# A change to a kernel

A Trainium2 kernel in raw Bass. Each change is traced through the code before it is run; then its result is given, and at the end why.

## The inputs

From the reference program:

~~~python
D_MODEL = 1024
BATCH = 1
SEQ = 256
DEPTH = 1
HEAD_DIM = 64
SB_HEADS = 8
SB_WIDTH = SB_HEADS * HEAD_DIM
RG_BLOCKS = 4
RG_BLOCK_DIM = 64
RG_WIDTH = RG_BLOCKS * RG_BLOCK_DIM
CA_HEADS = 4
CA_WIDTH = CA_HEADS * HEAD_DIM
D_MIX = SB_WIDTH + RG_WIDTH + CA_WIDTH
D_IN = 3 * SB_WIDTH + 2 * RG_WIDTH + CA_WIDTH
IN_SPLITS = (SB_WIDTH, 2 * SB_WIDTH, 3 * SB_WIDTH, 3 * SB_WIDTH + RG_WIDTH, 3 * SB_WIDTH + 2 * RG_WIDTH)
MEM_LEN = 256
CONV_WIDTH = 4
LRU_C = 8.0
SB_BLOCK = 128
N_EXPERTS = 64
TOP_K = 8
N_GROUPS = 8
TOPK_GROUPS = 4
D_EXPERT = 256
D_SHARED = 256
ROUTED_SCALE = 2.5
RMS_EPS = 1e-6
kernel_name = 'hybrid_stickbreak_rglru_memxattn_moe'
_drawn_inputs = setup_inputs
def setup_inputs(seed: int = 0) -> dict:
    key = jax.random.key(seed)
    ks = jax.random.split(key, 28)
    f = jnp.float32
    L = DEPTH
    def nrm(k, shape, fan_in):
        return jax.random.normal(k, shape, f) * fan_in ** -0.5
    def gain(k, shape):
        return 1.0 + 0.02 * jax.random.normal(k, shape, f)
    def small(k, shape):
        return 0.02 * jax.random.normal(k, shape, f)
    u = jax.random.uniform(ks[11], (L, RG_WIDTH), f, 0.9, 0.999)
    a0 = u ** (1.0 / LRU_C)
    lru_lambda = jnp.log(a0) - jnp.log1p(-a0)
    return {
        'x': jax.random.normal(ks[0], (BATCH, SEQ, D_MODEL), f),
        'mem': jax.random.normal(ks[1], (BATCH, MEM_LEN, D_MODEL), f),
        'norm_mix_g': gain(ks[2], (L, D_MODEL)),
        'norm_mem_g': gain(ks[3], (L, D_MODEL)),
        'w_in': nrm(ks[4], (L, D_MODEL, D_IN), D_MODEL),
        'conv_w': nrm(ks[5], (L, CONV_WIDTH, RG_WIDTH), CONV_WIDTH),
        'conv_b': small(ks[6], (L, RG_WIDTH)),
        'w_rgate': nrm(ks[7], (L, RG_BLOCKS, RG_BLOCK_DIM, RG_BLOCK_DIM), RG_BLOCK_DIM),
        'b_rgate': small(ks[8], (L, RG_WIDTH)),
        'w_igate': nrm(ks[9], (L, RG_BLOCKS, RG_BLOCK_DIM, RG_BLOCK_DIM), RG_BLOCK_DIM),
        'b_igate': small(ks[10], (L, RG_WIDTH)),
        'lru_lambda': lru_lambda,
        'w_mem_kv': nrm(ks[12], (L, D_MODEL, 2 * CA_WIDTH), D_MODEL),
        'q_norm_g': gain(ks[13], (L, HEAD_DIM)),
        'k_norm_g': gain(ks[14], (L, HEAD_DIM)),
        'g_out_sb': gain(ks[15], (L, SB_WIDTH)),
        'g_out_rg': gain(ks[16], (L, RG_WIDTH)),
        'g_out_ca': gain(ks[17], (L, CA_WIDTH)),
        'w_out': nrm(ks[18], (L, D_MIX, D_MODEL), D_MIX),
        'norm_ffn_g': gain(ks[19], (L, D_MODEL)),
        'w_router': nrm(ks[20], (L, D_MODEL, N_EXPERTS), D_MODEL),
        'router_bias': 0.01 * jax.random.normal(ks[21], (L, N_EXPERTS), f),
        'w_gate_e': nrm(ks[22], (L, N_EXPERTS, D_MODEL, D_EXPERT), D_MODEL),
        'w_up_e': nrm(ks[23], (L, N_EXPERTS, D_MODEL, D_EXPERT), D_MODEL),
        'w_down_e': nrm(ks[24], (L, N_EXPERTS, D_EXPERT, D_MODEL), D_EXPERT),
        'w_gate_sh': nrm(ks[25], (L, D_MODEL, D_SHARED), D_MODEL),
        'w_up_sh': nrm(ks[26], (L, D_MODEL, D_SHARED), D_MODEL),
        'w_down_sh': nrm(ks[27], (L, D_SHARED, D_MODEL), D_SHARED),
    }
def setup_inputs(seed=0):
    import zlib
    import numpy as np
    out = dict(_drawn_inputs(seed))
    spreads = {}
    factors = {'b_rgate': 3.591, 'b_igate': 2.779}
    for name, (base, spread) in spreads.items():
        noise = np.random.default_rng([zlib.crc32(name.encode()), seed]).standard_normal(out[name].shape)
        drawn = base * np.exp(spread * noise) if base else spread * noise
        out[name] = __import__('jax').numpy.asarray(drawn.astype(out[name].dtype))
    for name, factor in factors.items():
        out[name] = (out[name] * factor).astype(out[name].dtype)
    return out
~~~

## The kernel

This version passes the check below. Parts that the changes do not touch are left out, as marked.

~~~python
import concourse.bass as bass
from concourse import mybir
from contextlib import ExitStack
def hybrid_decoder_layer(
    nc: bass.Bass,
    x, x_t, mem, mem_t, vec_t, w_qk, w_v, w_rest, w_mem, wg_t, w_out, w_router, router_bias,
    w_gate_e, w_up_e, w_down_e, w_gate_sh, w_up_sh, w_down_sh, out,
):
    F32, F32R, BF16, I32 = mybir.dt.float32, mybir.dt.float32r, mybir.dt.bfloat16, mybir.dt.int32
    ALU = mybir.AluOpType
    ACT = mybir.ActivationFunctionType
    AX = mybir.AxisListType
    P = 128
    _, SEQ, D = x.shape
    NT = SEQ // P
    KD = D // P
    HD = 64
    SB, RG, CA = 512, 256, 256
    SB_HEADS, CA_HEADS = SB // HD, CA // HD
    NE, GROUPS, DE = w_router.shape[2], 8, w_gate_e.shape[3]
    EG = NE // GROUPS
    KH = DE // P
    SLOTS = 64
    FIXED, HALF, TABLE = 6, 30, 8
    STEPS, SHARED_AT = KD // 2, 18
    EPS = 1e-6
    HUGE = 3.0e38
    SCALE = HD ** -0.5
    CELLS = 18
    WARM_UP = 4
    class Group:
        def __init__(self, width, v, experts):
            self.width, self.v, self.experts, self.n = width, v, experts, P // width
            self.tile = None
# ... lines 35 to 51 left out
    NG, NV = len(groups), len(rank_of)
# ... lines 53 to 71 left out
    KB = 1024
# ... lines 73 to 79 left out
    def at(name, offset, shape, dt=F32):
        return nc.alloc_sbuf_tensor_at(name, shape, dt, offset=offset)
    class Space:
        def __init__(self, offset):
            self.offset = offset
        def __call__(self, name, shape, dt=F32):
            t = at(name, self.offset, shape, dt)
            n = 1
            for s in shape[1:]:
                n *= s
            self.offset += (n * (2 if dt == BF16 else 4) + 31) // 32 * 32
            return t
# ... lines 92 to 128 left out
    NZ = 3 * P
# ... lines 130 to 166 left out
    gate_T = rt("gate_T", [NE, SEQ])
    posv = rt("posv", [P, NT, NV])
    gatesv = rt("gatesv", [P, NT, NV, 2], F32R)
    perm = rt("perm", [NE, NV])
    ids = rt("ids", [1, NV], I32)
    assert rt.offset <= o_O + 12 * KB + 2080 + 6 * KB
    rt = Space(o_O + 12 * KB + 2080 + 8 * KB)
# ... lines 174 to 176 left out
    S = [rt(f"S{b}", [P, SEQ], F32R) for b in range(2)]
# ... lines 178 to 185 left out
    vec = r("vec", [P, 50])
    rank_row = at("rank_row", r.offset, [NE, NV])
    key = at("key", r.offset + 4 * NE, [NE, NE])
    above = at("above", r.offset + 8 * NE, [NE, NE])
# ... lines 190 to 213 left out
    before = r("before", [P, NE])
# ... lines 215 to 218 left out
    MIX, MEM, GOUT, CW, CB, BR, BI, LAM, QN, KN, GF = 0, 8, 16, 24, 32, 34, 36, 38, 40, 41, 42
    with ExitStack() as ctx:
        ps = ctx.enter_context(nc.psum_tensor("ps", [P, 8, 512], F32))
        U, T, Y, ACC = 0, 1, (2, 3), (4, 5, 6, 7)
        (
# ... lines 224 to 228 left out
            x2T_dve, split_act, rt_ps, score_act, route_dve, count_ps, cnt_dve,
            pick_dve, order_pool, perm_dve, perm_ps, ids_dve, gateT_ps, gateT_act, gatev_ps, split_dve, gather_ps, xg_act, xg_dve, gu_ps,
            sg_act, h_dve, hT_ps, hTs_dve, pt_ps, S_act, gslot_dve, y_ps, yhi_act, ylo_dve,
            ov_pick_dve, ov_gather_ps, ov_xg_act, ov_xg_dve, ov_pt_ps, ov_S_act, ov_gslot_dve, ov_gu_ps,
# ... lines 233 to 235 left out
        ) = [ctx.enter_context(nc.semaphore(name)) for name in """
# ... lines 237 to 240 left out
            score_act route_dve count_ps cnt_dve
            pick_dve order_pool perm_dve perm_ps ids_dve gateT_ps gateT_act gatev_ps split_dve gather_ps xg_act xg_dve gu_ps sg_act h_dve hT_ps hTs_dve pt_ps S_act gslot_dve y_ps             yhi_act ylo_dve ov_pick_dve ov_gather_ps ov_xg_act ov_xg_dve ov_pt_ps ov_S_act
            ov_gslot_dve ov_gu_ps ov_sg_act ov_h_dve ov_hT_ps ov_hTs_dve ov_y_ps ov_yhi_act ov_ylo_dve
            item_dve room_dve caps_dve item_ps extra_dve last_ps out_act out_dve stored tail_loaded residual_ps act_chain dve_chain pool_chain rg_dve ca_ss_dve
            ca_rt_act ca_rs_dve gates_dve ahi_act alo_dve whi_act wlo_dve yg_act ysum_pool g_rt_act
        """.split()]
        wA_loaded = [ctx.enter_context(nc.semaphore(f"wA_loaded{n}")) for n in range(8)]
        wR_loaded = [ctx.enter_context(nc.semaphore(f"wR_loaded{g}")) for g in range(3)]
        cell_loaded = [ctx.enter_context(nc.semaphore(f"cell_loaded{i}")) for i in range(CELLS)]
# ... lines 250 to 265 left out
        SUMS = (26, 33, 34)
        projections = [(g, t, half) for gs, ts in (((0,), (0, 1)), ((1, 2), (0,)), ((1, 2), (1,)))
                       for g in gs for t in ts for half in range(2)]
        ACT_K, DVE_K = [0, 1, 4, 5], [2, 3, 6, 7]
        def freed(eng, n):
            count = owner[:n + 1].count(owner[n])
            eng.wait_ge(unit_act if owner[n] == "act" else unit_dve, count)
        def wait_loaded(eng, part, e):
            eng.wait_ge(cell_loaded[cell_of[part, e]], 16 * fill_of[part, e])
# ... lines 275 to 282 left out
        def picks_built(c):
            return sum(NT * len(pick_parts[i]) for i in range(c + 1))
        def gates_summed(g):
            return sum(m.n for m in groups[:g.index + 1])
        def copied(eng, c, step):
            if c == 0:
                eng.wait_ge(xg_act, 2 * (step + 1))
            elif step % 2 == 0:
                eng.wait_ge(xg_act, 2 * (STEPS + 2 * (c - 1) + step // 2 + 1))
            else:
                eng.wait_ge(xg_dve, 2 * (c - 1) + step // 2 + 1)
        def load_cell(sp, part, e, src):
            i = cell_of[part, e]
            sp.dma_start((cell_d if part == "down" else cell_gu)[i][:], src).then_inc(cell_loaded[i], 16)
        def wait_cell(sp, part, e):
            held, _, at_group = taken_from[part, e]
            sp.wait_ge(y_ps if held == "down" else gu_ps, 2 * at_group + (1 if held == "gate" else 2))
        @block.sync
        def _(sp):
# ... lines 302 to 314 left out
            def expert(w, e, k):
                return w[0, e].rearrange("(p k) n -> p k n", k=k)
            def ranked(w, e, k):
                return w[0, bass.ds(e, 1)].rearrange("o (p k) n -> p (o k) n", k=k)
# ... lines 319 to 321 left out
            def load_fixed(part, e):
                load_cell(sp, part, e, expert(experts_of[part], e - 1, rows_of[part]))
            def load_shared(part):
                load_cell(sp, part, 0, shared_of[part][0].rearrange("(p k) n -> p k n", k=rows_of[part]))
# ... lines 326 to 355 left out
            for part, e in loads[CELLS:]:
                if e > FIXED and part == "gate" and e == min(g.experts[0] for g in groups if e in g.experts):
                    sp.wait_ge(ids_dve, 1)
                    n = next(g.n for g in groups if e in g.experts)
                    first, chosen = e, [nc.sync.value_load(ids[0:1, e + i - FIXED - 1:e + i - FIXED], min_val=0, max_val=NE - 1)
# ... lines 361 to 373 left out
            def store(n):
                for half in range(2):
                    c = slice(half * 512, (half + 1) * 512)
                    for t, sem in ((0, out_act), (1, out_dve)):
                        sp.wait_ge(sem, 2 * n + half + 1)
                        sp.dma_start(out[0, t * P:(t + 1) * P, c], x1[:, t, c]).then_inc(stored, 16)
                sp.wait_ge(stored, 64 * (n + 1))
# ... lines 381 to 397 left out
        def _(pool):
            chain = [0]
            def link(ins):
                chain[0] += 1
                ins.then_inc(pool_chain, 1)
                pool.wait_ge(pool_chain, chain[0])
            def diagonal(t, value_off, cmp, lo, n):
                return pool.affine_select(out=t, in_=t, compare_op=cmp, fill=value_off, base=lo, pattern=[[-1, n]],
                                          channel_multiplier=1)
# ... lines 407 to 440 left out
            def count_up(t, n, first, by_column, by_row):
                link(pool.iota(t, pattern=[[by_column, n]], base=first, channel_multiplier=by_row,
                               allow_small_or_imprecise_dtypes=True))
# ... lines 444 to 447 left out
            at_v = 0
            while at_v < NV:
                n = 1
                while at_v + n < NV and rank_of[at_v + n] == rank_of[at_v] + n:
                    n += 1
                count_up(rank_row[:, at_v:at_v + n], n, rank_of[at_v], 1, 0)
# ... lines 454 to 468 left out
            def link(ins):
                chain[0] += 1
                ins.then_inc(act_chain, 1)
                act.wait_ge(act_chain, chain[0])
            def squares(src, col, n0):
                for t in range(NT):
                    if n0 + t:
                        act.wait_ge(ssq_act, n0 + t)
                    nc.scalar.activation(ca_sq[:].rearrange("p a t c -> p (a t c)"), src[:, t, :], ACT.Square,
                                         accum_out=stat[:, col + t:col + t + 1]).then_inc(ssq_act, 1)
            def root(col, n):
                act.wait_ge(xn_dve, n)
                nc.scalar.activation(stat[:, col + 2:col + 4], stat[:, col + 2:col + 4], ACT.Sqrt).then_inc(std_act, 1)
# ... lines 482 to 489 left out
            def row():
                act.wait_ge(row_ps, 1)
                nc.scalar.copy(rstd_row[:], ps[:, 4, 0:SEQ]).then_inc(row_act, 1)
# ... lines 493 to 508 left out
            def split_a(i):
                if i:
                    act.wait_ge(unit_ps, 8)
                    act.wait_ge(memT_loaded, 16)
                    for k in range(KD):
                        nc.scalar.mul(memT_hi[:, k, :], memT_in[:, k, :], vec[:, MEM + k:MEM + k + 1]).then_inc(ahi_act, 1)
                else:
                    act.wait_ge(xT_act, KD // 2)
                    act.wait_ge(xT_dve, KD // 2)
                    nc.scalar.copy(hT_hi[:], hT[:]).then_inc(ahi_act, 1)
            def split_w(i):
                act.wait_ge((wV_loaded, kv_loaded)[i // 2], 16)
                c = slice(i % 2 * 4, i % 2 * 4 + 4)
                nc.scalar.copy((wV_hi, w_kv_hi)[i // 2][:, c, :], (wV, w_kv)[i // 2][:, c, :]).then_inc(whi_act, 1)
# ... lines 523 to 526 left out
            def square_and_gain(k):
                nc.scalar.activation(y_sq[:, k, :], yT[:, k, :], ACT.Square).then_inc(ysq_act, 1)
                nc.scalar.mul(yT[:, k, :], yT[:, k, :], vec[:, GOUT + k:GOUT + k + 1]).then_inc(yg_act, 1)
# ... lines 530 to 593 left out
            def high_part(t):
                act.wait_ge(xn_dve, 6 + 2 * t)
                nc.scalar.mul(xhi[:, t].rearrange("p k q -> p (k q)"), x1[:, t, :], stat[:, 2 + t:3 + t]).then_inc(split_act, 1)
# ... lines 597 to 612 left out
            def evac_rows(c, step):
                for k in (2 * step, 2 * step + 1):
                    nc.scalar.mul(xg[c % 2][:, k, :], ps[:, Y[step % 2], k % 2 * 2 * P:(k % 2 + 1) * 2 * P],
                                  vec[:, GF + k:GF + k + 1]).then_inc(xg_act, 1)
# ... lines 617 to 648 left out
            def result(half, n_last):
                act.wait_ge(last_ps, n_last)
                c = slice(half * 512, (half + 1) * 512)
                nc.scalar.copy(x1[:, 0, c], ps[:, ACC[half], :]).then_inc(out_act, 1)
# ... lines 653 to 666 left out
        def _(dve):
            chain = [0]
            def link(ins):
                chain[0] += 1
                ins.then_inc(dve_chain, 1)
                dve.wait_ge(dve_chain, chain[0])
            def mean_eps(col, n_ssq):
                dve.wait_ge(ssq_act, n_ssq)
                nc.vector.tensor_scalar(stat[:, col + 2:col + 4], stat[:, col:col + 2], 1.0 / D, EPS, ALU.mult,
                                        ALU.add).then_inc(xn_dve, 1)
            def inverse(col, n_std):
                dve.wait_ge(std_act, n_std)
                nc.vector.reciprocal(stat[:, col + 2:col + 4], stat[:, col + 2:col + 4]).then_inc(xn_dve, 1)
# ... lines 680 to 727 left out
            def split_a(i):
                if i:
                    for k in range(KD):
                        dve.wait_ge(ahi_act, 2 + k)
                        nc.vector.scalar_tensor_tensor(memT_lo[:, k, :], memT_in[:, k, :], vec[:, MEM + k:MEM + k + 1],
                                                       memT_hi[:, k, :].bitcast(F32), ALU.mult, ALU.subtract).then_inc(alo_dve, 1)
                else:
                    dve.wait_ge(ahi_act, 1)
                    nc.vector.tensor_tensor(hT_lo[:], hT[:], hT_hi[:].bitcast(F32), ALU.subtract).then_inc(alo_dve, 1)
            def split_w(i):
                dve.wait_ge(whi_act, i + 1)
                c = slice(i % 2 * 4, i % 2 * 4 + 4)
                nc.vector.tensor_tensor((wV_lo, w_kv_lo)[i // 2][:, c, :], (wV, w_kv)[i // 2][:, c, :],
                                        (wV_hi, w_kv_hi)[i // 2][:, c, :].bitcast(F32), ALU.subtract).then_inc(wlo_dve, 1)
# ... lines 742 to 762 left out
            def gelu_argument():
                freed(dve, 16)
                freed(dve, 17)
                link(nc.vector.tensor_tensor(rg_g[:], gate[:], gate[:], ALU.mult))
                link(nc.vector.tensor_scalar(rg_g[:], rg_g[:], 0.044715, 1.0, ALU.mult, ALU.add))
                nc.vector.tensor_tensor(rg_g[:], rg_g[:], gate[:], ALU.mult).then_inc(gelu_dve, 1)
# ... lines 769 to 817 left out
            def ca_max(h):
                dve.wait_ge(unit_ps, 23 + h)
                link(nc.vector.reduce_max(mx[:, :, h], ps[:, (22 + h) % 4, :].rearrange("p (t m) -> p t m", t=NT), AX.X))
                nc.vector.tensor_scalar(mx[:, :, h], mx[:, :, h], -SCALE, None, ALU.mult).then_inc(camax_dve, 1)
            def ca_norm(h):
                b = h % 2
                freed(dve, 22 + h)
                sums = stat[:, 8 + 2 * b:10 + 2 * b]
                link(nc.vector.reciprocal(sums, sums))
                for t in range(NT):
                    nc.vector.tensor_scalar(ca_p[b][:, t, :], ca_p[b][:, t, :], stat[:, 8 + 2 * b + t:9 + 2 * b + t],
                                            None, ALU.mult).then_inc(cap_dve, 1)
            def ca_evac(h):
                dve.wait_ge(unit_ps, 28 + h)
                if h == 2:
                    dve.wait_ge(oca_ps, 1)
                if h == 3:
                    dve.wait_ge(unit_ps, 32)
                nc.vector.tensor_copy(ca_pT[h % 2][:], ps[:, (27 + h) % 4, :].rearrange("p (m q) -> p m q", m=2)).then_inc(unit_dve, 1)
            def ca_result(j):
                dve.wait_ge(unit_ps, 32 + j)
                nc.vector.tensor_copy(yT[:, 6 + j, :], ps[:, (31 + j) % 4, 0:SEQ]).then_inc(oca_dve, 1)
            def mean_square(g, width):
                dve.wait_ge(unit_ps, SUMS[g] + 1)
                nc.vector.tensor_scalar(g_rs[:, g, :], ps[:, SUMS[g] % 4, 0:NT], 1.0 / width, EPS, ALU.mult,
                                        ALU.add).then_inc(unit_dve, 1)
            def residual(u):
                g, t, half = projections[u]
                if t == 0 and half == 0:
                    dve.wait_ge(g_rt_act, g + 1)
                    link(nc.vector.reciprocal(g_rs[:, g, :], g_rs[:, g, :]))
                dve.wait_ge(wo_ps, u + 1)
                if g:
                    dve.wait_ge(x1_dve, projections.index((g - 1, t, half)) + 1)
                c = slice(half * 512, (half + 1) * 512)
                nc.vector.scalar_tensor_tensor(x1[:, t, c], ps[:, ACC[2 * t + half], :], g_rs[:, g, t:t + 1], x1[:, t, c],
                                               ALU.mult, ALU.add).then_inc(x1_dve, 1)
# ... lines 855 to 884 left out
            residual(4)
            mean_square(2, CA)
            for u in range(5, 8):
                residual(u)
            def x1_mean(t):
                dve.wait_ge(ssq_act, 5 + t)
                nc.vector.tensor_scalar(stat[:, 2 + t:3 + t], stat[:, t:t + 1], 1.0 / D, EPS, ALU.mult, ALU.add).then_inc(xn_dve, 1)
            def x1_rstd(t):
                dve.wait_ge(std_act, 3 + t)
                nc.vector.reciprocal(stat[:, 2 + t:3 + t], stat[:, 2 + t:3 + t]).then_inc(xn_dve, 1)
            def evac_x2T(t, half):
                dve.wait_ge(x2T_ps, 2 * t + half + 1)
                c = GF + 4 * half
                nc.vector.tensor_tensor(xn2T[:, 4 * half:4 * half + 4, t * P:(t + 1) * P],
                                        ps[:, 2 * t + half, :].rearrange("p (k q) -> p k q", k=4),
                                        vec[:, c:c + 4].unsqueeze(2).to_broadcast([P, 4, P]), ALU.mult).then_inc(x2T_dve, 1)
            def low_part(t):
                dve.wait_ge(split_act, t + 1)
                nc.vector.scalar_tensor_tensor(xlo[:, t].rearrange("p k q -> p (k q)"), x1[:, t, :], stat[:, 2 + t:3 + t],
                                               xhi[:, t].rearrange("p k q -> p (k q)").bitcast(F32), ALU.mult,
                                               ALU.subtract).then_inc(split_dve, 1)
            def route():
                def for_both_tiles(op):
                    for t in range(NT):
                        op(t).then_inc(dve_chain, 1)
                    chain[0] += NT
                    dve.wait_ge(dve_chain, chain[0])
                dve.wait_ge(score_act, NT)
                link(nc.vector.tensor_tensor(choice[:], score[:], rbias[:].unsqueeze(1).to_broadcast([P, NT, NE]), ALU.add))
                for g in range(GROUPS):
                    for t in range(NT):
                        nc.vector.max(top8[:, t, g, :], choice[:, t, g * EG:(g + 1) * EG]).then_inc(dve_chain, 1)
                chain[0] += GROUPS * NT
                dve.wait_ge(dve_chain, chain[0])
                link(nc.vector.tensor_tensor(grp[:, :, 0:GROUPS], top8[:, :, :, 0], top8[:, :, :, 1], ALU.add))
                for_both_tiles(lambda t: nc.vector.max(gtop[:, t, :], grp[:, t, :]))
                for_both_tiles(lambda t: nc.vector.match_replace(grep[:, t, :], gtop[:, t, :], grp[:, t, :], -HUGE))
                link(nc.vector.tensor_tensor(grep[:, :, 0:GROUPS], grep[:, :, 0:GROUPS], grp[:, :, 0:GROUPS], ALU.is_equal))
                for_both_tiles(lambda t: nc.vector.scalar_tensor_tensor(
                    cand[:, t, :].rearrange("p (g e) -> p g e", g=GROUPS),
                    grep[:, t, 0:GROUPS].unsqueeze(2).to_broadcast([P, GROUPS, EG]), -HUGE,
                    choice[:, t, :].rearrange("p (g e) -> p g e", g=GROUPS), ALU.mult, ALU.add))
                for_both_tiles(lambda t: nc.vector.max(gtop[:, t, :], cand[:, t, :]))
                for_both_tiles(lambda t: nc.vector.match_replace(repl[:, t, :], gtop[:, t, :], cand[:, t, :], HUGE))
                nc.vector.tensor_scalar(picked[:], repl[:], HUGE, None, ALU.is_equal).then_inc(route_dve, 1)
            x1_mean(0)
            residual(8)
            x1_rstd(0)
            residual(9)
            residual(10)
            residual(11)
            evac_x2T(0, 0)
            evac_x2T(0, 1)
            x1_mean(1)
            evac_x2T(1, 0)
            x1_rstd(1)
            evac_x2T(1, 1)
            low_part(0)
            dve.wait_ge(rb_loaded, 16)
            dve.wait_ge(consts, 3)
            link(nc.vector.memset(grp[:, :, 12:16], -HUGE))
            route()
            dve.wait_ge(route_dve, 1)
            link(nc.vector.tensor_scalar(repl[:], repl[:], HUGE, None, ALU.is_equal))
            low_part(1)
            dve.wait_ge(count_ps, 1)
            link(nc.vector.scalar_tensor_tensor(posm[:], ps[:, T, 0:NT * NE].rearrange("p (t e) -> p t e", t=NT), 1.0,
                                                repl[:], ALU.add, ALU.mult))
            def build_pick(c):
                for column, v, width, n, tile in pick_parts[c]:
                    if tile == 0:
                        link(nc.vector.tensor_copy(one_gate[:, 0:1], ones[:, 0:1]))
                        link(nc.vector.tensor_scalar(one_gate[:, 1:2], ones[:, 0:1], 0.0, None, ALU.mult))
                    for t in range(NT):
                        if tile is not None:
                            nc.vector.tensor_scalar(pick[c % 2][:, t, column:column + P], ident[:], float(t == tile), None,
                                                    ALU.mult).then_inc(pick_dve, 1)
                            continue
                        src = posm[:, t, v:v + n] if v < FIXED else posv[:, t, v - FIXED:v - FIXED + n]
                        nc.vector.tensor_tensor(
                            pick[c % 2][:, t, column:column + n * width].rearrange("p (e s) -> p e s", s=width),
                            iota1[:, 0:width].unsqueeze(1).to_broadcast([P, n, width]),
                            src.unsqueeze(2).to_broadcast([P, n, width]), ALU.is_equal).then_inc(pick_dve, 1)
            build_pick(0)
            dve.wait_ge(order_pool, 1)
            CNT, CNT_COL = NT * NE, 3 * NE + SEQ
            nc.vector.tensor_scalar(pos_T[:], ps[0:NE, T, 3 * NE:3 * NE + SEQ], 513.0, None, ALU.add).then_inc(perm_dve, 1)
            nc.vector.tensor_copy(cnt[:], ps[:, T, CNT:CNT + NE]).then_inc(cnt_dve, 1)
            link(nc.vector.scalar_tensor_tensor(key_col[:], ps[0:NE, T, CNT_COL:CNT_COL + 1], 64.0, bcol[:], ALU.mult, ALU.add))
            dve.wait_ge(cnt_dve, 1)
            link(nc.vector.scalar_tensor_tensor(key[:], cnt[0:NE, :], 64.0, brow[0:NE, :], ALU.mult, ALU.add))
            link(nc.vector.tensor_scalar(above[:], key[:], key_col[:], None, ALU.is_gt))
            link(nc.vector.reduce_sum(rank[:], above[:], AX.X))
            nc.vector.tensor_scalar(perm[:], rank_row[:], rank[:], None, ALU.is_equal).then_inc(perm_dve, 1)
            link(nc.vector.tensor_tensor(gatew[:], repl[:], score[:], ALU.mult))
            link(nc.vector.reduce_sum(stat[:, 4:6], gatew[:], AX.X))
            dve.wait_ge(perm_ps, 1)
            nc.vector.tensor_copy(ids[:], ps[0:1, T, 2 * P:2 * P + NV]).then_inc(ids_dve, 1)
            link(nc.vector.tensor_scalar(stat[:, 4:6], stat[:, 4:6], 1e-20, None, ALU.add))
            link(nc.vector.reciprocal(stat[:, 4:6], stat[:, 4:6]))
            for t in range(NT):
                link(nc.vector.tensor_scalar(gatew[:, t, :], gatew[:, t, :], stat[:, 4 + t:5 + t], 2.5, ALU.mult, ALU.mult))
            def split_gates(dst, src):
                link(nc.vector.tensor_copy(dst[:, :, :, 0:1], src))
                nc.vector.tensor_tensor(dst[:, :, :, 1:2], src, dst[:, :, :, 0:1].bitcast(F32),
                                        ALU.subtract).then_inc(gates_dve, 1)
            split_gates(gates2, gatew[:].unsqueeze(3))
            dve.wait_ge(perm_ps, 2)
            link(nc.vector.tensor_copy(posv[:], ps[:, T, 0:NT * NV].rearrange("p (t v) -> p t v", t=NT)))
            dve.sem_inc(ids_dve, 1)
            build_pick(1)
            def room_left():
                link(nc.vector.tensor_scalar(room[:, 0:1], rank[:], float(HALF), float(SLOTS // 2), ALU.is_lt, ALU.mult))
                for limit, cmp, more in ((2.0, ALU.is_lt, SLOTS), (float(NE - FIXED), ALU.is_ge, SLOTS // 2)):
                    link(nc.vector.tensor_scalar(room[:, 1:2], rank[:], limit, float(more), cmp, ALU.mult))
                    link(nc.vector.tensor_tensor(room[:, 0:1], room[:, 0:1], room[:, 1:2], ALU.add))
                link(nc.vector.tensor_scalar(room[:, 0:1], room[:, 0:1], float(SLOTS // 2), None, ALU.add))
                nc.vector.tensor_scalar(above[:], ident[0:NE, 0:NE], room[:, 0:1], None, ALU.mult).then_inc(room_dve, 1)
            def list_extra():
                link(nc.vector.tensor_tensor(cnt[:], cnt[:], caps[:], ALU.subtract))
                link(nc.vector.tensor_scalar(blk[:], cnt[:], 0.0, None, ALU.is_gt))
                for more in (1, 2, 3):
                    link(nc.vector.scalar_tensor_tensor(blk[:], cnt[:], float(more * SLOTS), blk[:], ALU.is_gt, ALU.add))
                link(nc.vector.tensor_tensor_scan(end[:], blk[:], before[:], 0.0, ALU.add, ALU.add))
                link(nc.vector.tensor_scalar(before[:], end[:], row[:], None, ALU.is_le))
                link(nc.vector.reduce_sum(item[:, 0:1], before[:], AX.X))
                link(nc.vector.tensor_tensor(blk[:], blk[:], before[:], ALU.mult))
                link(nc.vector.reduce_sum(item[:, 1:2], blk[:], AX.X))
                link(nc.vector.tensor_scalar(item[:, 2:3], item[:, 0:1], float(NE), float(SEQ), ALU.is_ge, ALU.mult))
                link(nc.vector.tensor_scalar(item[:, 3:4], item[:, 0:1], 1.0, None, ALU.add))
                link(nc.vector.tensor_scalar(before[:], iota1[:, 0:NE], item[:, 3:4], None, ALU.is_equal))
                link(nc.vector.tensor_tensor(before[:], before[:], caps[:], ALU.mult))
                link(nc.vector.reduce_sum(item[:, 3:4], before[:], AX.X))
                link(nc.vector.tensor_tensor(item[:, 1:2], row[:], item[:, 1:2], ALU.subtract))
                link(nc.vector.tensor_scalar(item[:, 1:2], item[:, 1:2], float(SLOTS), item[:, 3:4], ALU.mult, ALU.add))
                link(nc.vector.tensor_scalar(item[:, 1:2], item[:, 1:2], float(SEQ), item[:, 2:3], ALU.min, ALU.max))
                link(nc.vector.tensor_scalar(item[:, 0:1], item[:, 0:1], float(NE - 1), None, ALU.min))
                nc.vector.tensor_copy(item[:, 3:4], item[:, 1:2]).then_inc(item_dve, 1)
                link(nc.vector.tensor_scalar(end[:, 0:1], end[:, NE - 1:NE], 0.5, 0.25, ALU.mult, ALU.add))
                link(nc.vector.tensor_scalar(end[:, 0:1], end[:, 0:1], 8388608.0, None, ALU.add))
                link(nc.vector.tensor_scalar(end[:, 0:1], end[:, 0:1], -8388608.0, None, ALU.add))
                link(nc.vector.tensor_copy(n_extra[:], end[:, 0:1]))
            def slot_gates(dst, sem, n=2):
                for side in range(n):
                    rws = slice(side * P // n, (side + 1) * P // n)
                    nc.vector.reduce_sum(dst[rws], ps[rws, T, SEQ + 2 * side:SEQ + 2 * side + 2], AX.X).then_inc(sem, 1)
            def hidden(dst, sem):
                nc.vector.tensor_tensor(dst[:].rearrange("q k p -> q (k p)"), e_sg[:], ps[:, U, DE:2 * DE], ALU.mult).then_inc(sem, 1)
            def hidden_T(sem):
                nc.vector.tensor_copy(e_hT[:], ps[:, U, 0:2 * P].rearrange("p (k t) -> p k t", k=KH)).then_inc(sem, 1)
            def extra_pair(i):
                for side in range(2):
                    e = nc.vector.value_load(extra[0:1, bass.ds(2 * i + side, 1)], min_val=0, max_val=NE - 1)
                    first = nc.vector.value_load(extra[0:1, bass.ds(2 * i + (P + side), 1)], min_val=SLOTS // 2, max_val=SEQ)
                    for t in range(NT):
                        nc.vector.tensor_tensor(pick[0][:, t, side * SLOTS:(side + 1) * SLOTS], iota1[:, bass.ds(first, SLOTS)],
                                                posm[:, t, bass.ds(e, 1)].to_broadcast([P, SLOTS]),
                                                ALU.is_equal).then_inc(ov_pick_dve, 1)
                dve.wait_ge(ov_gather_ps, 2 * i + 2)
# ... lines 1044 to 1057 left out
            def group(g):
# ... lines 1059 to 1078 left out
                if g.index == 1:
                    dve.wait_ge(gatev_ps, 1)
                    split_gates(gatesv, ps[:, U, 0:NT * NV].rearrange("p (t v) -> p t v", t=NT).unsqueeze(3))
                    nc.vector.tensor_copy(caps[:], ps[:, U, 2 * P:2 * P + NE]).then_inc(caps_dve, 1)
                dve.wait_ge(gslot_dve, gates_summed(g))
# ... lines 1084 to 1091 left out
            def result(half, n_last):
                dve.wait_ge(last_ps, n_last)
                c = slice(half * 512, (half + 1) * 512)
                nc.vector.tensor_copy(x1[:, 1, c], ps[:, ACC[2 + half], :]).then_inc(out_dve, 1)
# ... lines 1096 to 1109 left out
        def _(pe):
# ... lines 1111 to 1221 left out
                    for h, o in pair:
                        mm(o, v_sb[:, 0, h * HD:(h + 1) * HD], wT[h % 2][:, 0:SEQ], start=True, stop=False)
                    for h, o in pair:
                        mm(o[:, P:SEQ], v_sb[:, 1, h * HD:(h + 1) * HD], wT[h % 2][:, SEQ:NZ], start=False,
                           stop=True).then_inc(o_ps, 1)
            def ca_out(h):
                if h == 0:
                    freed(pe, 12)
                    freed(pe, 13)
                freed(pe, 27 + h)
                n = 31 + h // 2
                o = ps[h % 2 * HD:(h % 2 + 1) * HD, n % 4, 0:SEQ]
                for m in range(2):
                    last = mm(o, v_ca[:, m, h * HD:(h + 1) * HD], ca_pT[h % 2][:, m, :], start=m == 0, stop=m == 1)
                last.then_inc(unit_ps if h % 2 else oca_ps, 1)
            def project(u, part=None):
                g, t, half = projections[u]
                if u == 0:
                    pe.wait_ge(wo_loaded, 16)
                if g:
                    pe.wait_ge(x1_dve, projections.index((g - 1, t, half)) + 1)
                chunks = ((0, 1, 2, 3), (4, 5), (6, 7))[g]
                for k in part or chunks:
                    if t == 0 and half == 0:
                        pe.wait_ge(yg_act, k + 1)
                    last = mm(ps[:, ACC[2 * t + half], :], yT[:, k, t * P:(t + 1) * P],
                              wo[:, k, half * 512:(half + 1) * 512], start=k == chunks[0], stop=k == chunks[-1])
                if k == chunks[-1]:
                    last.then_inc(wo_ps, 1)
            project(0, (0, 1, 2))
            for n in range(22, 26):
                unit(n)
            project(0, (3,))
            unit(26)
            project(1)
            unit(27)
            unit(28)
            project(2)
            unit(29)
            unit(30)
            ca_out(0)
            ca_out(1)
            project(3)
            ca_out(2)
            ca_out(3)
            unit(33)
            project(4)
            project(5)
            unit(34)
            for u in range(6, 11):
                project(u)
            pe.wait_ge(rt_loaded, 16)
            def transpose_x1(t):
                pe.wait_ge(x1_dve, 8 + 4 * t)
                for k in range(KD):
                    last = nc.tensor.transpose(ps[:, 2 * t + k // 4, k % 4 * P:(k % 4 + 1) * P], x1[:, t, k * P:(k + 1) * P], ident[:])
                    if k % 4 == 3:
                        last.then_inc(x2T_ps, 1)
            def router(t):
                pe.wait_ge(x2T_dve, 2 * t + 2)
                for k in range(KD):
                    last = mm(ps[:, 2 * t, 0:NE], xn2T[:, k, t * P:(t + 1) * P], w_rt[:, k, :],
                              start=k == 0, stop=k == KD - 1)
                last.then_inc(rt_ps, 1)
            def add_residual():
                for t in range(NT):
                    for half in range(2):
                        last = mm(ps[:, ACC[2 * t + half], :], ident[:], x1[:, t, half * 512:(half + 1) * 512],
                                  start=True, stop=False, skip_group_check=True)
                last.then_inc(residual_ps, 1)
            project(11)
            transpose_x1(0)
            transpose_x1(1)
            router(0)
            router(1)
            add_residual()
            pe.wait_ge(route_dve, 1)
            pe.wait_ge(order_pool, 1)
            pb = ps[:, T, :]
            mm(pb[:, 0:NE], upper[:], picked[:, 0, :], start=True, stop=True)
            mm(pb[:, NE:2 * NE], upper[:], picked[:, 1, :], start=True, stop=False)
            mm(pb[:, NE:2 * NE], ones_b[:], picked[:, 0, :], start=False, stop=True)
            mm(pb[:, 2 * NE:3 * NE], ones_b[:], picked[:, 0, :], start=True, stop=False)
            mm(pb[:, 2 * NE:3 * NE], ones_b[:], picked[:, 1, :], start=False, stop=True)
            pt = ps[0:NE, T, 3 * NE:3 * NE + SEQ + 1]
            mm(pt[:, 0:P], picked[:, 0, :], upper_off[:], start=True, stop=True)
            mm(pt[:, P:SEQ], picked[:, 1, :], upper_off[:], start=True, stop=False)
            mm(pt[:, P:SEQ], picked[:, 0, :], ones_b[:], start=False, stop=True)
            for t in range(NT):
                last = mm(pt[:, SEQ:SEQ + 1], picked[:, t, :], ones_b[:, 0:1], start=t == 0, stop=t == NT - 1)
            last.then_inc(count_ps, 1)
            def gather_step(c, step):
                for k in (2 * step, 2 * step + 1):
                    o = ps[:, Y[step % 2], k % 2 * 2 * P:(k % 2 + 1) * 2 * P]
                    for i, (part, t) in enumerate(((xhi, 0), (xhi, 1), (xlo, 0), (xlo, 1))):
                        last = mm(o, part[:, t, k, :], pick[c % 2][:, t, :], start=i == 0, stop=i == 3)
                last.then_inc(gather_ps, 1)
            def order_ids():
                pe.wait_ge(perm_dve, 2)
                pe.wait_ge(cnt_dve, 1)
                mm(ps[0:1, T, 2 * P:2 * P + NV], row[0:NE, :], perm[:], start=True, stop=True).then_inc(perm_ps, 1)
            def order_slots():
                pe.wait_ge(ids_dve, 1)
                for t in range(NT):
                    last = mm(ps[:, T, t * NV:(t + 1) * NV], pos_T[:, t * P:(t + 1) * P], perm[:], start=True, stop=True)
                last.then_inc(perm_ps, 1)
            pe.wait_ge(split_dve, 2)
            pe.wait_ge(pick_dve, picks_built(0))
            for step in range(STEPS):
                if step >= 2:
                    copied(pe, 0, step - 2)
                gather_step(0, step)
            order_ids()
            def gate_or_up(rows, part, cells, sem, chunk=None):
                w, cols = P // len(cells), slice(0, DE) if part == "gate" else slice(DE, 2 * DE)
                for k in range(KD):
                    if chunk is not None and k % 2 == 0:
                        copied(pe, chunk, k // 2)
                    for side, i in enumerate(cells):
                        last = mm(ps[side * w:(side + 1) * w, U, cols], rows(k, slice(side * w, (side + 1) * w)),
                                  cell_gu[i][:, k, :], start=k == 0, stop=k == KD - 1)
                last.then_inc(sem, 1)
            def hidden_T(h, sem):
                for kk in range(KH):
                    last = nc.tensor.transpose(ps[:, U, kk * P:(kk + 1) * P], h[:, kk, :], ident[:])
                last.then_inc(sem, 1)
            def slots_T(picks, gate_cols, n, sem):
                for t in range(NT):
                    nc.tensor.transpose(ps[:, T, t * P:(t + 1) * P], picks(t).bitcast(F32), ident[:])
                for t in range(NT):
                    last = mm(ps[:, T, SEQ:SEQ + 2 * n], picks(t), gate_cols(t), start=t == 0, stop=t == NT - 1)
                last.then_inc(sem, 1)
            def down(cells, sem, halves=range(2)):
                w = P // len(cells)
                for half in halves:
                    for kk in range(KH):
                        for side, n in enumerate(cells):
                            last = mm(ps[side * w:(side + 1) * w, Y[half], :], e_hT[:, kk, side * w:(side + 1) * w],
                                      cell_d[n][:, kk, half * 512:(half + 1) * 512], start=kk == 0, stop=kk == KH - 1)
                    last.then_inc(sem, 1)
            def scatter(to_token, sem=None, halves=range(2)):
                for half in halves:
                    for t in range(NT):
                        for i, y in enumerate((yhi, ylo)):
                            last = mm(ps[:, ACC[2 * t + half], :], to_token[:, t * P:(t + 1) * P],
                                      y[:, half * 512:(half + 1) * 512], start=False,
                                      stop=sem is not None and i == 1, skip_group_check=True)
                        if sem is not None:
                            last.then_inc(sem, 1)
            def extra_pair(i):
                pe.wait_ge(ov_pick_dve, 4 * i + 4)
                for k in range(KD):
                    for j, (part, t) in enumerate(((xhi, 0), (xhi, 1), (xlo, 0), (xlo, 1))):
                        last = mm(ps[:, Y[k // 4], k % 4 * P:(k % 4 + 1) * P], part[:, t, k, :], pick[0][:, t, 0:P],
                                  start=j == 0, stop=j == 3)
                    if k % 4 == 3:
                        last.then_inc(ov_gather_ps, 1)
                for t in range(NT):
                    nc.tensor.transpose(ps[:, T, t * P:(t + 1) * P], pick[0][:, t, 0:P].bitcast(F32), ident[:])
                for side in range(2):
                    e = nc.tensor.value_load(extra[0:1, bass.ds(2 * i + side, 1)], min_val=0, max_val=NE - 1)
                    for t in range(NT):
# ... lines 1384 to 1402 left out
            def group(g):
# ... lines 1404 to 1419 left out
                def picked_slots():
                    v = g.v
                    if g.tile is not None:
                        slots_T(lambda t: buf[:, t, c0:c0 + P], lambda t: one_gate[:], g.n, pt_ps)
                        return
                    gate_of = (lambda t: gates2[:, t, v:v + g.n, :]) if v < FIXED else (lambda t: gatesv[:, t, v - FIXED:v - FIXED + g.n, :])
                    slots_T(lambda t: buf[:, t, c0:c0 + P], lambda t: gate_of(t).rearrange("p n two -> p (n two)"), g.n, pt_ps)
# ... lines 1427 to 1452 left out
                if g.index == 0:
                    pe.wait_ge(gates_dve, 1)
                    pe.wait_ge(ids_dve, 2)
                if g.index == TABLE:
                    pe.wait_ge(extra_dve, 1)
# ... lines 1458 to 1467 left out
                if g.index == 1:
                    pe.wait_ge(hTs_dve, 2)
                    pe.wait_ge(room_dve, 1)
                    for t in range(NT):
                        mm(ps[:, U, t * NV:(t + 1) * NV], gate_T[:, t * P:(t + 1) * P], perm[:], start=True, stop=True)
                    mm(ps[:, U, 2 * P:2 * P + NE], ones[0:NE, :], above[:], start=True, stop=True).then_inc(gatev_ps, 1)
                for e in g.experts:
# ... lines 1475 to 1483 left out
                else:
                    down(cells, y_ps)
            pe.sem_inc(ov_gu_ps, 1)
            pe.sem_inc(ov_y_ps, 1)
            for g in groups:
                group(g)
# ... lines 1490 to 1499 left out
def kernel(**inputs):
# ... lines 1501 to 1506 left out
    def add(name, a):
        a = _np.ascontiguousarray(a)
        arrays[f"in_{name}"] = a
        args.append(nc.dram_tensor(f"in_{name}", a.shape, _mybir.dt.from_np(a.dtype), kind="ExternalInput").ap())
    def blocks(a, n):
        return a.reshape(a.shape[0] // 128, 128, a.shape[1] // n, n).transpose(2, 1, 0, 3)
    rows = [inputs[name][0].reshape(-1, 128) for name in
            ("norm_mix_g", "norm_mem_g", "g_out_sb", "g_out_rg", "g_out_ca", "conv_w", "conv_b", "b_rgate", "b_igate", "lru_lambda")]
    rows += [_np.tile(inputs[name][0], 2).reshape(1, 128) for name in ("q_norm_g", "k_norm_g")]
# ... lines 1516 to 1529 left out
    def lanes(a):
        n, m = a.shape[-2:]
        return a.reshape(a.shape[:-2] + (n // 128, 128, m)).swapaxes(-3, -2).reshape(a.shape)
# ... lines 1533 to 1536 left out
    o = nc.dram_tensor("out_0", inputs["x"].shape, _mybir.dt.float32, kind="ExternalOutput").ap()
# ... lines 1538 to 1541 left out
~~~

## The check

Each version is built for the chip and then run in the instruction-level simulator with its race detector on. The run must end, and the outputs must be finite and agree with the reference within bounds. A version can fail by a data race, a semaphore race, a deadlock, NaN or inf, wrong values, a read of memory that it has not written, or a refusal by the build. The simulator fills memory that was never written with NaN and refuses most reads of bytes that still belong to an earlier tile.

## Change 1, to the kernel above

~~~diff
--- before.py
+++ after.py
@@ -931,10 +931,10 @@
             residual(8)
             x1_rstd(0)
             residual(9)
+            evac_x2T(0, 0)
+            evac_x2T(0, 1)
             residual(10)
             residual(11)
-            evac_x2T(0, 0)
-            evac_x2T(0, 1)
             x1_mean(1)
             evac_x2T(1, 0)
             x1_rstd(1)
@@ -990,8 +990,8 @@
                                         ALU.subtract).then_inc(gates_dve, 1)
             split_gates(gates2, gatew[:].unsqueeze(3))
             dve.wait_ge(perm_ps, 2)
-            link(nc.vector.tensor_copy(posv[:], ps[:, T, 0:NT * NV].rearrange("p (t v) -> p t v", t=NT)))
-            dve.sem_inc(ids_dve, 1)
+            nc.vector.tensor_copy(posv[:], ps[:, T, 0:NT * NV].rearrange("p (t v) -> p t v", t=NT)).then_inc(ids_dve, 1)
+            dve.wait_ge(ids_dve, 2)
             build_pick(1)
             def room_left():
                 link(nc.vector.tensor_scalar(room[:, 0:1], rank[:], float(HALF), float(SLOTS // 2), ALU.is_lt, ALU.mult))
@@ -1268,7 +1268,7 @@
             project(4)
             project(5)
             unit(34)
-            for u in range(6, 11):
+            for u in range(6, 10):
                 project(u)
             pe.wait_ge(rt_loaded, 16)
             def transpose_x1(t):
@@ -1289,10 +1289,11 @@
                         last = mm(ps[:, ACC[2 * t + half], :], ident[:], x1[:, t, half * 512:(half + 1) * 512],
                                   start=True, stop=False, skip_group_check=True)
                 last.then_inc(residual_ps, 1)
+            transpose_x1(0)
+            project(10)
             project(11)
-            transpose_x1(0)
+            router(0)
             transpose_x1(1)
-            router(0)
             router(1)
             add_residual()
             pe.wait_ge(route_dve, 1)
@@ -1321,7 +1322,6 @@
                 pe.wait_ge(cnt_dve, 1)
                 mm(ps[0:1, T, 2 * P:2 * P + NV], row[0:NE, :], perm[:], start=True, stop=True).then_inc(perm_ps, 1)
             def order_slots():
-                pe.wait_ge(ids_dve, 1)
                 for t in range(NT):
                     last = mm(ps[:, T, t * NV:(t + 1) * NV], pos_T[:, t * P:(t + 1) * P], perm[:], start=True, stop=True)
                 last.then_inc(perm_ps, 1)
@@ -1331,7 +1331,8 @@
                 if step >= 2:
                     copied(pe, 0, step - 2)
                 gather_step(0, step)
-            order_ids()
+                if step == 2:
+                    order_ids()
             def gate_or_up(rows, part, cells, sem, chunk=None):
                 w, cols = P // len(cells), slice(0, DE) if part == "gate" else slice(DE, 2 * DE)
                 for k in range(KD):
~~~

### Trace

1. The hunks in order.
- DVE: `evac_x2T(0, 0/1)` moves above `residual(10)`. It reads banks 0 and 1, writes `xn2T`, and uses `x2T_ps`, `x2T_dve`.
- DVE: the `posv` copy now carries `then_inc(ids_dve, 1)` followed by `wait_ge(ids_dve, 2)`, in place of `link` plus `sem_inc`.
- PE: the projection loop stops at 9.
- PE: the order becomes `transpose_x1(0)`, `project(10)`, `project(11)`, `router(0)`, `transpose_x1(1)`, `router(1)`.
- PE: `order_slots` loses `wait_ge(ids_dve, 1)`; it writes bank T = 1.
- PE: `order_ids()` moves inside the gather loop, after step 2.

2. Is tile 0 of `x1` finished at the earlier transpose? The projection indices are 0-3 for g=0, 4-5 for g=1 t=0, 6-7 for g=2 t=0, 8-9 for g=1 t=1, 10-11 for g=2 t=1. `transpose_x1(0)` waits `x1_dve` 8, so residuals 0-7 are complete and tile 0 is final. Residuals 8-11 write only `x1[:, 1, c]`. `transpose_x1(1)` waits 12.

3. Do the moved waits form a cycle? DVE after residual 9 waits `x2T_ps` 1 and 2; PE supplies these after `project(9)` once `rt_loaded` and `x1_dve` 8 hold. PE then runs `project(10)`, whose wait is `x1_dve` 9, and `project(11)`, whose wait is 10; residuals 8 and 9 precede the evacuations. DVE residual 10 waits `wo_ps` 11, given by `project(10)`. `router(0)` waits `x2T_dve` 2, already given. `transpose_x1(1)` waits 12, given by residual 11. There is no cycle here.

4. Banks in that stretch: tile 0 transposes use 0 and 1, projects 10 and 11 use 6 and 7, `router(0)` uses bank 0 after both evacuations of tile 0, and tile 1 transposes use 2 and 3. Residual 8 has read bank 6 before `project(10)` by the wait for 9. ACT reading scores from bank 0 meets only PE writes in 2 and 3 and those of `add_residual()` in 4 to 7. These are disjoint.

5. `xn2T` is now written while projects 10 and 11 may still read `yT` and `wo`. Whether their bytes overlap depends on allocations among the omitted lines, so this stays open.

6. The `posv` change: DVE increments `ids_dve` once on the ids copy, then once on the posv copy's completion, and waits for 2 before `build_pick(1)`. The increment on the instruction marks completion. The PE's `ids_dve` 2 still means that posv is built.

7. `order_ids` after step 2: it waits `perm_dve` 2 and `cnt_dve` 1. DVE reaches both through `build_pick(0)` and `order_pool`, with no wait on a later gather. The T reads for `pos_T`, `cnt` and `key_col` all precede the `perm` write that gives `perm_dve` 2. The product lands in T columns 256 onward. Gather steps use Y banks 2 and 3, so steps 3 does not touch T. That move is ordered.

8. What now separates `order_slots` from the ids copy? DVE does `wait_ge(perm_ps, 1)`, then `tensor_copy(ids[:], ps[0:1, T, 2 * P:2 * P + NV]).then_inc(ids_dve, 1)`. PE in `order_slots` writes `ps[:, T, t * NV:(t + 1) * NV]`, all 128 partitions of the same bank, quadrant 0 included. The columns differ from the ids columns, but the Trainium skill's PSUM page says that two engines in one bank and quadrant collide even at disjoint columns. Its operand `perm` was covered by `perm_dve` 2, which was met before the ids copy.

9. Could another wait cover it? The call site is left out. It must precede the group-0 wait `pe.wait_ge(ids_dve, 2)`, since posv waits `perm_ps` 2, which only `order_slots` gives. The wait just before that one, `gates_dve` 1, would have covered it, but the two are printed adjacent with no call between. DVE results of group 0 come after posv on DVE, so PE cannot wait for them earlier. The other gather waits are `copied(pe, 0, ...)`, on `xg_act` only, which orders ACT and not the ids copy. An earlier unseen wait on `gates_dve` would make the printed one redundant. Moving `order_ids` earlier gives time, not order: DVE must still finish `gatew` and a `reduce_sum` before the copy, while PE runs one more gather step.

10. The removed wait is thus the only visible edge between the DVE read of bank 1 and the next PE write there. The forecast is a data race on PSUM bank T. The possible `xn2T` overlap is second and of the same kind. Nothing found points to a hang or a build refusal.

Verdict before the run: it fails with a data race (chance of passing: 12 in 100).

### Result

The version failed with a data race.

~~~text
PsumBankConflict: PSUM bank conflict (core 0): PE WRITE(ps) and the earlier DVE READ(ps) both use PSUM bank 1, partitions 0-31, and nothing orders them: the earlier instruction is DVE instruction #228 and engine PE is only synchronized with DVE instructions through #225.
Prior Instruction I-2697 : DVE TensorCopy wait:S[perm_ps]>=1 out=[dt.int32@ids_170_set:[[58, 1], [1, 58]]] in=[dt.float32@ps_set+768:[[4096, 1], [1, 58]]]  update:S[ids_dve]++1
Current Instruction I-3999 :  PE Matmult out=[dt.float32@ps_set+512:[[4096, 128], [1, 58]]] in=[dt.float32@perm_169_set:[[58, 64], [1, 58]], dt.float32@pos_T_165_set:[[256, 64], [1, 128]]] start_tensor_calc=True stop_tensor_calc=True tile_size=(64, 128) tile_position=(0, 0) 
~~~

## Trying a fix

Steps 8 to 10 found this fault. The prior instruction, I-2697, is the `ids` copy, DVE #228, reading bank 1 on partition 0; the current one, I-3999, is the first matmul of `order_slots`, while PE has followed DVE only through #225. The repair must put the removed `ids_dve` wait back.

~~~diff
--- before.py
+++ after.py
@@ -1323,4 +1323,5 @@
                 mm(ps[0:1, T, 2 * P:2 * P + NV], row[0:NE, :], perm[:], start=True, stop=True).then_inc(perm_ps, 1)
             def order_slots():
+                pe.wait_ge(ids_dve, 1)
                 for t in range(NT):
                     last = mm(ps[:, T, t * NV:(t + 1) * NV], pos_T[:, t * P:(t + 1) * P], perm[:], start=True, stop=True)
~~~

The increment of `ids_dve` to 1 rides on the `ids` copy, so PE writes bank 1 only after that read. The copy needs `perm_ps` 1, which `order_ids` gives before `order_slots`, so no cycle arises. The run got past the moved evacuations without a report, which lowers the risk of an `xn2T` overlap. What remains is a semaphore race on the two `ids_dve` increments: both come from DVE, and the second waits for `perm_ps` 2, after the PE wait. Chance of passing: 88 in 100.

The patched version passed the check.

The run confirms that the restored wait removes the reported conflict and that no other shows in the simulator; the patched version was not run on a chip. It cures the fault and gives up only the change's removal of that wait, so the PE write can no longer overlap the ids copy. The try's "must put the removed `ids_dve` wait back" is too strong: step 9 names `gates_dve` 1 as another cover. The kept moves were not tested one by one.

## Why change 1 failed

The Trainium skill's PSUM page gives the rule: a TensorE write and a VectorE read in one bank and quadrant collide even at disjoint columns, with `PSUM_COLLISION` and mostly wrong read data if they overlap in time on a chip. Before the change, `pe.wait_ge(ids_dve, 1)` in `order_slots` kept them apart by waiting for the copy's own completion increment.

The trace in hindsight. The forecast was right. Step 8 decided it by pairing the ids copy with the `order_slots` write, and step 9 ruled out the other printed edges. Step 9 relied on a left-out call site, inferred from the posv wait on `perm_ps` 2; the message confirms the missing edge. Step 5 left the `xn2T` bytes open. The patched version keeps that move and passed, so the simulator met no conflict there; nothing about the chip follows. The moves in steps 2 to 4, 6 and 7 hold, and the patched version keeps them too.

To carry over. When a wait between engines is removed, list every pair of accesses by the two engines, reads and writes alike, to the same PSUM bank and 32-partition quadrant that it ordered, disjoint columns included, and find another completion edge for each.
